# A change to a kernel

A Trainium2 kernel in Tile for eight cores. Each change is traced through the code before it is run; then its result is given, and at the end why.

## The inputs

From the reference program:

~~~python
D_MODEL = 1024
BATCH = 1
SEQ = 512
DEPTH = 2
N_MIXERS = 2
N_NSA_LAYERS = (DEPTH + 1) // 2
N_FOX_LAYERS = DEPTH // 2
HEAD_DIM = 64
N_HEADS = D_MODEL // HEAD_DIM
HQ = N_HEADS * HEAD_DIM
NSA_GROUPS = 4
NSA_REP = N_HEADS // NSA_GROUPS
NSA_KV = NSA_GROUPS * HEAD_DIM
CMP_LEN = 32
CMP_STRIDE = 16
SEL_LEN = 64
N_SEL = 16
WINDOW = 512
PHI_HIDDEN = 256
Q_CHUNK = 64
N_BRANCH = 3
NSA_PROJ = HQ + 6 * NSA_KV + N_BRANCH * N_HEADS
FORCE_SCORE = 1e4
FOX_BLOCK = 128
FOX_PROJ = 3 * HQ + N_HEADS
D_FF = 2816
CONV_WIDTH = 3
ROPE_THETA = 10000.0
ALPHA = (2 * DEPTH) ** 0.25
BETA = (8 * DEPTH) ** -0.25
LN_EPS = 1e-5
kernel_name = "nsa_fox_interleaved_deepnorm_convffn"
_drawn_inputs = setup_float32
def setup_float32(seed: int = 0) -> dict:
    key = jax.random.key(0)
    ks = jax.random.split(key, 24)
    nrm = jax.random.normal
    f32 = jnp.float32
    NA, NF = N_NSA_LAYERS, N_FOX_LAYERS
    return {
        "x": nrm(ks[0], (BATCH, SEQ, D_MODEL), f32),
        "nsa_w_in": nrm(ks[1], (NA, D_MODEL, NSA_PROJ), f32) * D_MODEL ** -0.5,
        "nsa_b_gate": nrm(ks[2], (NA, N_BRANCH * N_HEADS), f32) * 0.1,
        "nsa_pe": nrm(ks[3], (NA, CMP_LEN, HEAD_DIM), f32) * 0.1,
        "nsa_phik_w1": nrm(ks[4], (NA, CMP_LEN * HEAD_DIM, PHI_HIDDEN), f32) * (CMP_LEN * HEAD_DIM) ** -0.5,
        "nsa_phik_b1": nrm(ks[5], (NA, PHI_HIDDEN), f32) * 0.02,
        "nsa_phik_w2": nrm(ks[6], (NA, PHI_HIDDEN, HEAD_DIM), f32) * PHI_HIDDEN ** -0.5,
        "nsa_phiv_w1": nrm(ks[7], (NA, CMP_LEN * HEAD_DIM, PHI_HIDDEN), f32) * (CMP_LEN * HEAD_DIM) ** -0.5,
        "nsa_phiv_b1": nrm(ks[8], (NA, PHI_HIDDEN), f32) * 0.02,
        "nsa_phiv_w2": nrm(ks[9], (NA, PHI_HIDDEN, HEAD_DIM), f32) * PHI_HIDDEN ** -0.5,
        "nsa_w_o": nrm(ks[10], (NA, HQ, D_MODEL), f32) * HQ ** -0.5 * BETA,
        "fox_w_in": nrm(ks[11], (NF, D_MODEL, FOX_PROJ), f32) * D_MODEL ** -0.5,
        "fox_b_f": jax.random.uniform(ks[12], (NF, N_HEADS), f32, 1.0, 5.0),
        "fox_w_o": nrm(ks[13], (NF, HQ, D_MODEL), f32) * HQ ** -0.5 * BETA,
        "ffn_w_up": nrm(ks[14], (DEPTH, D_MODEL, 2 * D_FF), f32) * D_MODEL ** -0.5,
        "ffn_conv_w": nrm(ks[15], (DEPTH, CONV_WIDTH, 2 * D_FF), f32) * CONV_WIDTH ** -0.5,
        "ffn_conv_b": nrm(ks[16], (DEPTH, 2 * D_FF), f32) * 0.02,
        "ffn_w_down": nrm(ks[17], (DEPTH, D_FF, D_MODEL), f32) * D_FF ** -0.5 * BETA,
        "ln1_g": 1.0 + nrm(ks[18], (DEPTH, D_MODEL), f32) * 0.02,
        "ln1_b": nrm(ks[19], (DEPTH, D_MODEL), f32) * 0.02,
        "ln2_g": 1.0 + nrm(ks[20], (DEPTH, D_MODEL), f32) * 0.02,
        "ln2_b": nrm(ks[21], (DEPTH, D_MODEL), f32) * 0.02,
    }
def setup_float32(seed=0):
    import zlib
    import numpy as np
    out = dict(_drawn_inputs(seed))
    spreads = {}
    factors = {'nsa_b_gate': 8.0,
     'nsa_pe': 5.609,
     'nsa_phik_w1': 2.995,
     'nsa_phik_b1': 58.251,
     'nsa_phik_w2': 2.926,
     'nsa_phiv_b1': 8.0,
     'ffn_conv_b': 6.115}
    for name, (base, spread) in spreads.items():
        noise = np.random.default_rng([zlib.crc32(name.encode()), seed]).standard_normal(out[name].shape)
        drawn = base * np.exp(spread * noise) if base else spread * noise
        out[name] = __import__('jax').numpy.asarray(drawn.astype(out[name].dtype))
    for name, factor in factors.items():
        out[name] = (out[name] * factor).astype(out[name].dtype)
    return out
def setup_inputs():
    return {k: jnp.asarray(v).astype(jnp.bfloat16) for k, v in setup_float32(0).items()}
~~~

## The kernel

This version passes the check below. Parts that the changes do not touch are left out, as marked.

~~~python
import numpy as np
import ml_dtypes
import concourse.bass as bass
from concourse import mybir
BF = mybir.dt.bfloat16
F32 = mybir.dt.float32
I32 = mybir.dt.int32
ACT = mybir.ActivationFunctionType
ALU = mybir.AluOpType
AX = mybir.AxisListType.X
GROUPS = [list(range(8))]
ALPHA = 4.0 ** 0.25
NEG = -1.0e30
PARTS = [(0, 256), (256, 256)]
# ... lines 15 to 17 left out
def _consts():
    q = np.arange(128)
    ident = np.eye(128, dtype=np.float32)
    mask = np.where(q[None, :] > q[:, None], NEG, 0.0).astype(np.float32)
    rot = np.zeros((128, 128), np.float32)
    for m in range(128):
        if m % 64 < 32:
            rot[m + 32, m] = -1.0
        else:
            rot[m - 32, m] = 1.0
    inv = 10000.0 ** (-np.arange(0, 64, 2, dtype=np.float64) / 64)
    ang = np.arange(512)[None, :] * np.tile(inv, 4)[:, None]
    cm = np.zeros((128, 4, 32), np.float32)
    for i in range(4):
# ... lines 32 to 45 stand in the diff
    cdram = nc.inline_tensor(_consts(), name="consts")
    W = [n // 8 for _, n in PARTS]
    with tc.sbuf_pool(name="c", bufs=1) as cp, tc.sbuf_pool(name="wk", bufs=2) as wk, \
            tc.psum_pool(name="big", bufs=5) as pbig, tc.psum_pool(name="acc", bufs=1) as pacc, \
            tc.psum_pool(name="sm", bufs=2) as psm:
        def t1(shape, dt, name, tag=None):
            return cp.tile(shape, dt, name=name, tag=tag or name)
        hist, paced = [], []
        def load(o, i):
            d = SY.dma_start(out=o, in_=i)
            if paced and len(hist) >= DEPTH:
                tc.add_manual_dep(d.ins, hist[-DEPTH].ins.name,
# ... lines 58 to 64 stand in the diff
        ident = cst[:, 0:128]
        mask = cst[:, 128:256]
        rot = cst[:, 256:384]
        cos = cst[:, 384:896]
# ... lines 69 to 96 stand in the diff
        rows = t1([68, 128], BF, "rows")
        G.dma_start(out=rows[64:66, :], in_=ins["nsa_phik_b1"][0].rearrange("(c p) -> c p", p=128))
        G.dma_start(out=rows[66:68, :], in_=ins["nsa_phiv_b1"][0].rearrange("(c p) -> c p", p=128))
        for n, nm in enumerate(["ln1_g", "ln1_b", "ln2_g", "ln2_b"]):
            G.dma_start(out=rows[16 * n:16 * n + 16, :], in_=ins[nm].rearrange("l (m p) -> (l m) p", p=128))
        w2k = t1([128, 2, 128], BF, "w2k")
        w2v = t1([128, 2, 64], BF, "w2v")
# ... lines 104 to 109 stand in the diff
                        in_=ins["ffn_conv_w"][:, :, bass.ds(pid * 352 + 2816 * hf, 352)].rearrange("l t n -> (l t) n"))
            G.dma_start(out=cvr[8 * hf + 6:8 * hf + 8, :], in_=ins["ffn_conv_b"][:, bass.ds(pid * 352 + 2816 * hf, 352)])
        G.dma_start(out=bg[:, 6:8], in_=ins["fox_b_f"][0:1, bass.ds(pid * 2, 2)])
        wo = [t1([128, 8, 1024], BF, "wo0"), None]
# ... lines 114 to 116 left out
        fq = t1([128, 8, 128], BF, "fq")
        fk = t1([128, 8, 128], BF, "fk")
        fv = t1([128, 8, 130], BF, "fv")
        def load_wo(l):
            src = (ins["nsa_w_o"] if l == 0 else ins["fox_w_o"])[0].rearrange("(k p) n -> p k n", p=128)
            if l == 1:
                wo[1] = t1([128, 8, 1024], BF, "wo1", "A")
            for q in range(8):
                load(wo[l][:, q], src[:, q])
        def load_up(l):
            src = ins["ffn_w_up"][l].rearrange("(k p) n -> p k n", p=128)
            for q in range(2):
                for hf in range(2):
                    load(wup[l][:, 4 * q:4 * q + 4, hf, :], src[:, 4 * q:4 * q + 4, bass.ds(pid * 352 + 2816 * hf, 352)])
        def load_dn(l):
            src = ins["ffn_w_down"][l]
            for c in range(3):
                kk = 128 if c < 2 else 96
                load(wdn[l][0:kk, c, :], src[bass.ds(pid * 352 + 128 * c, kk), :])
# ... lines 136 to 139 left out
        load(fq[:], fin[:, :, bass.ds(pid * 128, 128)])
        load(fk[:], fin[:, :, bass.ds(pid * 128 + 1024, 128)])
        load(fv[:, :, 0:128], fin[:, :, bass.ds(pid * 128 + 2048, 128)])
        load(fv[:, :, 128:130], fin[:, :, bass.ds(pid * 2 + 3072, 2)])
        avg = t1([128, 128], BF, "avg")
# ... lines 145 to 152 stand in the diff
                px = psm.tile([128, 4, 128], BF, tag="s", name="px")
                for m in range(4):
                    T.transpose(px[:, m, :], xn[:, i, 128 * (4 * hh + m):128 * (4 * hh + m) + 128], ident)
                eng = V.tensor_copy if hh == 0 else S.copy
                eng(xT[:, 4 * hh:4 * hh + 4, 128 * i:128 * i + 128], px[:])
        par = t1([128, 68], F32, "par")
        peT = t1([128, 32], F32, "peT")
        cv = t1([128, 3, 16], F32, "cv")
        def par_prep():
            pt = psm.tile([128, 512], BF, tag="s", name="pt")
            T.transpose(pt[:, 0:68], rows[:, :], ident[0:68, 0:68])
# ... lines 164 to 169 stand in the diff
        def cv_prep():
            for c in range(3):
                kk = 128 if c < 2 else 96
                pt3 = psm.tile([128, 512], BF, tag="s", name="pt3")
                T.transpose(pt3[0:kk, 0:16], cvr[:, 128 * c:128 * c + kk], ident[0:16, 0:16])
                V.tensor_copy(cv[0:kk, c, :], pt3[0:kk, 0:16])
        def lnp(n, l):
            return par[:, 16 * n + 8 * l:16 * n + 8 * l + 8]
        def exchange(dst, src, stream, shared, **pat):
            with tc.collective(replica_groups=GROUPS, shared_outs=[shared], sems=1, stream=stream) as cc:
                (recv,) = cc.sems
# ... lines 181 to 197 stand in the diff
                T.matmul(ps[h][:, 0:n].rearrange("p (j q) -> p j q", q=128), negm[:, h:h + 1].broadcast_to([128, 128]),
                         ident.unsqueeze(1).broadcast_to([128, i + 1, 128]), start=True, stop=False)
            for j in range(i + 1):
                for h in range(2):
                    T.matmul(ps[h][:, 128 * j:128 * j + 128], kd[HS[h], 128 * j:128 * j + 128],
                             qT[HS[h], 128 * i:128 * i + 128], start=False, stop=False)
            pp = []
# ... lines 205 to 216 stand in the diff
            p, (t0, n) = next((k, pn) for k, pn in enumerate(PARTS) if pn[0] <= 128 * i < pn[0] + pn[1])
# ... lines 218 to 229 stand in the diff
            sm = wk.tile([128, 6, w], F32, tag="sm", name="sm")
            mu, v, y, yy, t = (sm[:, k] for k in range(5))
            S.activation(v, st[:, 0], ACT.Square)
            V.tensor_copy(mu, st[:, 0])
            V.scalar_tensor_tensor(v, st[:, 1], 1e-5, v, ALU.add, ALU.subtract)
# ... lines 235 to 242 left out
            V.scalar_tensor_tensor(y, t, 5.0, y, ALU.add, ALU.mult)
            V.tensor_tensor(z[:], z[:], y.unsqueeze(1).broadcast_to([128, 8, w]), ALU.mult)
            xo = t1([128, 8, w], F32, "xo_" + name)
            xb = wk.tile([128, 8, w], BF, tag="xb", name="xb")
            V.tensor_tensor(xb[:], z[:], b.unsqueeze(2).broadcast_to([128, 8, w]), ALU.add)
# ... lines 248 to 259 stand in the diff
                G.memset(ev[:, :, 0:2], 0.0)
            else:
                G.tensor_copy(ev[:, :, 0:2], prev[:, :, -2:])
            exchange(ev[:, :, 2:2 + n].rearrange("p m (r t) -> p m r t", r=8), xb[:], f"s{p}", ev[:, :, 2:2 + n],
                     repeat="R p m t -> S p m R t")
        def up(l, p, c, ev):
            t0, n = PARTS[p]
# ... lines 267 to 285 left out
        def down(l, p, gg):
            t0, n = PARTS[p]
            w = W[p]
            yp = wk.tile([128, 8, 8, w], BF, tag=f"yp{p}", name="yp", bufs=1)
            for q in range(4):
# ... lines 291 to 295 left out
                        T.matmul(ps[:, mm, :], wdn[l][0:kk, c, 128 * m:128 * m + 128], gg[c][0:kk], start=c == 0, stop=c == 2)
                (S.copy if q % 2 == 0 else V.tensor_copy)(
                    yp[:, :, 2 * q:2 * q + 2, :].rearrange("p s m t -> p m s t"), ps[:].rearrange("p m (s t) -> p m s t", s=8))
            rv = wk.tile([128, 8, 8, w], BF, tag=f"yr{p}", name="yr", bufs=1)
# ... lines 300 to 310 stand in the diff
                T.matmul(ps[:], w[:, m, :], xT[:, m], start=m == 0, stop=m == 7)
            return ps
        qT = t1([128, 512], BF, "qT")
        qr = t1([128, 512], BF, "qr")
        kT = t1([128, 512], BF, "kT")
        ks2 = t1([128, 512], BF, "ks2")
        kw2 = t1([128, 512], BF, "kw2")
        def rope(src):
            pr = pbig.tile([128, 512], F32, tag="b", name="pr")
            T.matmul(pr[:], rot, src[:], start=True, stop=True)
            a = wk.tile([128, 512], BF, tag="ra", name="ra", bufs=1)
            V.tensor_tensor(a[:], src[:], cos, ALU.mult)
# ... lines 323 to 328 stand in the diff
        V.tensor_tensor(qr[:], a[:], c[:], ALU.add)
        a, c = rope(kT)
        for lo in (0, 64):
# ... lines 332 to 402 stand in the diff
            S.activation(sc[:], sc[:], ACT.Exp, scale=0.125)
# ... lines 404 to 423 stand in the diff
                    for j in range(i + 1):
                        T.matmul(po[:, h, b, :], pps[b][h][:, 128 * j:128 * j + 128], vv[:, j, b, :], start=j == 0, stop=j == i)
            cf = wk.tile([128, 2, 2], F32, tag="cf", name="cf")
            V.reciprocal(cf[:], po[:, :, :, 64])
            V.tensor_tensor(cf[:], cf[:], gate[:, i, :].rearrange("p (h b) -> p h b", h=2)[:, :, 1:3], ALU.mult)
            ow = wk.tile([128, 2, 2, 64], F32, tag="ow", name="ow")
            V.tensor_tensor(ow[:], po[:, :, :, 0:64], cf[:].unsqueeze(3).broadcast_to([128, 2, 2, 64]), ALU.mult)
            ob = wk.tile([128, 2, 64], F32, tag="ob", name="ob", bufs=4)
            V.tensor_tensor(ob[:], ow[:, :, 0], ow[:, :, 1], ALU.add)
            return ob
        def nsa_out(i, oT, ob):
            oc = wk.tile([128, 2, 64], BF, tag="oc", name="oc")
            V.tensor_tensor(oc[:], ob[:], ocm[:, i], ALU.add)
# ... lines 437 to 443 stand in the diff
            fst["qF"] = [t1([128, 512], BF, f"qF{h}") for h in range(2)]
            fst["kF"] = [t1([128, 512], BF, f"kF{h}") for h in range(2)]
# ... lines 446 to 463 stand in the diff
                for m in range(8):
                    T.matmul(pz[:, i, :], ev[:, m, 2 + 128 * i:130 + 128 * i], fv[:, m, 128:130], start=m == 0, stop=False)
                T.matmul(pz[:, i, :], onesr[:], bg[:, 6:8], start=False, stop=True)
            fz = wk.tile([128, 6, k, 2], F32, tag="fz", name="fz")
            z, e, y, ey, nn, dd = (fz[:, j] for j in range(6))
# ... lines 469 to 471 left out
            V.scalar_tensor_tensor(y, e, -3.28, e, ALU.add, ALU.mult)
            V.tensor_scalar(y, y, -0.3035, None, ALU.mult)
            S.activation(ey, y, ACT.Exp)
            V.scalar_tensor_tensor(nn, e, 1.0, ey, ALU.add, ALU.subtract)
            V.scalar_tensor_tensor(dd, e, 1.0, ey, ALU.add, ALU.add)
# ... lines 477 to 511 stand in the diff
            for h in range(2):
                ps = pbig.tile([128, 512], F32, tag="b", name="ps1")
# ... lines 514 to 519 stand in the diff
                (V.tensor_copy if h else S.copy)(qF[h][64:65, 128 * i:128 * i + 128], pm[32 * h:32 * h + 1, :])
        def fox_exps(i):
            n = 128 * (i + 1)
            qF, kF = fst["qF"], fst["kF"]
            pp = []
            for h in range(2):
                ps = pbig.tile([128, 512], F32, tag="b", name="ps2")
                for j in range(i + 1):
                    T.matmul(ps[:, 128 * j:128 * j + 128], kF[h][:, 128 * j:128 * j + 128],
                             qF[h][:, 128 * i:128 * i + 128], start=j == 0, stop=False)
                T.matmul(ps[:, 128 * i:n], mask, ident, start=False, stop=True)
                e = wk.tile([128, 512], BF, tag="pp", name="pp", bufs=8)
# ... lines 532 to 538 stand in the diff
                for j in range(i + 1):
                    T.matmul(po[:, h, :], pp[h][:, 128 * j:128 * j + 128], vf[:, j, h, :], start=j == 0, stop=j == i)
            cf = wk.tile([128, 2], F32, tag="cff", name="cff")
# ... lines 542 to 548 stand in the diff
            return rv
        def evs(l, tag):
            return [t1([128, 8, n + 2], BF, f"ev{l}{tag}{p}", f"ev{tag}{p}") for p, (t0, n) in enumerate(PARTS)]
        def new_o(l):
            return [t1([128, 8, W[p]], BF, f"oT{l}{p}", f"oT{p}") for p in range(2)]
        def store(p, xb):
            t0, n = PARTS[p]
            w = W[p]
            pf = psm.tile([128, 2, 128], BF, tag="s", name="pf")
            for m in range(8):
                T.transpose(pf[32 * (m // 2):32 * (m // 2) + w, m % 2, :], xb[:, m, :], ident)
            of = wk.tile([128, 256], BF, tag="of", name="of")
            V.tensor_copy(of[:], pf[:].rearrange("p a d -> p (a d)"))
            fa = t1([128, 8, 256], BF, f"fa{p}", "BA"[p])
            exchange(fa[:], of[:], f"s{p}", fa[:], repeat="R p f -> S p R f")
            for mm in range(4):
# ... lines 565 to 639 stand in the diff
~~~

## The check

Each version is built for the chip and then run in the instruction-level simulator with its race detector on. The run must end, and the outputs must be finite and agree with the reference within bounds. A version can fail by a data race, a semaphore race, a deadlock, NaN or inf, wrong values, a read of memory that it has not written, or a refusal by the build. The simulator fills memory that was never written with NaN and refuses most reads of bytes that still belong to an earlier tile. Tile gives a tile its slot at its first write; tiles of one tag take their slots in the order in which the code first writes them, while other ready work may be reordered; a deadlock over slots is found when the kernel is built. The race detector takes semaphore waits and drains, with what follows from them, as order. Queue order serves between TensorE's matmuls and transposes, except in the row-tile case below; on another engine it does not order a compute instruction's write after an earlier compute instruction's read, whatever the distance. It also counts as data races, when nothing orders them, two engines on one PSUM bank and 32-partition quadrant, reads included; two matmuls from different row tiles of one tiling mode into one bank and quadrant; and two Pool instructions in which different Q7 cores both read or both write the same 16 partitions, the cores being counted from each operand's start partition. A wait on an engine's compute instruction covers its earlier compute instructions. Most reads of SBUF or PSUM bytes last written under another tensor's name are refused, padding included.

## Change 1, to the kernel above

~~~diff
--- before.py
+++ after.py
@@ -32,14 +32,18 @@
         for b in range(32):
             cm[:, i, b] = np.where((b < 31) & (16 * b + 31 <= 128 * i + q), 0.0, NEG)
     triu = np.where(q[None, :] >= q[:, None], 1.0, 0.0).astype(np.float32)
-    sel = np.zeros((128, 2, 128), np.float32)
-    sel[0:2, 0, :] = 1.0
-    sel[2:4, 1, :] = 1.0
-    parts = [ident, mask, rot, np.cos(ang), np.sin(ang), cm.reshape(128, 128), triu, sel.reshape(128, 256)]
+    parts = [ident, mask, rot, np.cos(ang), np.sin(ang), cm.reshape(128, 128), triu]
     return np.concatenate(parts, axis=1).astype(ml_dtypes.bfloat16)
 def kernel(tc, ins, outs):
     nc = tc.nc
-    V, S, T, G, SY = nc.vector, nc.scalar, nc.tensor, nc.gpsimd, nc.sync
+    V, S, G, SY = nc.vector, nc.scalar, nc.gpsimd, nc.sync
+    class T:
+        @staticmethod
+        def matmul(*a, **k):
+            return tc.keep_in_program_order(nc.tensor.matmul(*a, **k))
+        @staticmethod
+        def transpose(*a, **k):
+            return tc.keep_in_program_order(nc.tensor.transpose(*a, **k))
     out = outs[0][0]
     pid = nc.partition_id()
     grp = pid // 2
@@ -58,7 +62,7 @@
                                   mybir.DependencyInfo(mybir.DependencyClass.Sync, mybir.DependencyReason.DATA), reason="pace loads")
             hist.append(d)
         xn = t1([128, 4, 1024], BF, "xn", "B")
-        cst = t1([128, 1920], BF, "cst")
+        cst = t1([128, 1664], BF, "cst")
         SY.dma_start(out=cst[:, 0:128], in_=cdram[:, 0:128])
         for i in range(4):
             SY.dma_start(out=xn[:, i, :], in_=ins["x"][0, 128 * i:128 * i + 128, :])
@@ -69,28 +73,25 @@
         sin = cst[:, 896:1408]
         cmask = cst[:, 1408:1536].rearrange("p (i b) -> p i b", i=4)
         triu_b = cst[:, 1536:1664]
-        sel = cst[:, 1664:1920].rearrange("p (h q) -> p h q", h=2)
         win = ins["nsa_w_in"][0].rearrange("(k p) n -> p k n", p=128)
         wq = t1([128, 8, 128], BF, "wq")
         wk2 = t1([128, 8, 128], BF, "wk2")
         wv = t1([128, 8, 134], BF, "wv")
         wc = t1([128, 8, 128], BF, "wc")
+        load(wc[:, :, 0:64], win[:, :, bass.ds(grp * 64 + 1024, 64)])
+        load(wc[:, :, 64:128], win[:, :, bass.ds(grp * 64 + 1280, 64)])
         SY.dma_start(out=wq[:], in_=win[:, :, bass.ds(pid * 128, 128)])
-        load(cst[:, 128:1920], cdram[:, 128:1920])
         load(wk2[:, :, 0:64], win[:, :, bass.ds(grp * 64 + 1536, 64)])
         load(wk2[:, :, 64:128], win[:, :, bass.ds(grp * 64 + 2048, 64)])
-        load(wv[:, :, 0:64], win[:, :, bass.ds(grp * 64 + 1792, 64)])
-        load(wv[:, :, 64:128], win[:, :, bass.ds(grp * 64 + 2304, 64)])
-        load(wv[:, :, 128:134], win[:, :, bass.ds(pid * 6 + 2560, 6)])
-        load(wc[:, :, 0:64], win[:, :, bass.ds(grp * 64 + 1024, 64)])
-        load(wc[:, :, 64:128], win[:, :, bass.ds(grp * 64 + 1280, 64)])
+        load(cst[:, 128:1664], cdram[:, 128:1664])
         w1 = t1([128, 32, 256], BF, "w1", "A")
-        for q in range(2):
-            lo = 16 * q
-            for hv, nm in ((0, "nsa_phik_w1"), (64, "nsa_phiv_w1")):
+        for hv, nm in ((0, "nsa_phik_w1"), (64, "nsa_phiv_w1")):
+            for lo in (0, 16):
                 load(w1[hv:hv + 64, lo:lo + 16], ins[nm][0].rearrange("(l d) h -> d l h", d=64)[:, lo:lo + 16])
-        bg = t1([1, 8], BF, "bg")
-        G.dma_start(out=bg[:, 0:6], in_=ins["nsa_b_gate"][0:1, bass.ds(pid * 6, 6)])
+            if hv == 0:
+                load(wv[:, :, 0:64], win[:, :, bass.ds(grp * 64 + 1792, 64)])
+                load(wv[:, :, 64:128], win[:, :, bass.ds(grp * 64 + 2304, 64)])
+                load(wv[:, :, 128:134], win[:, :, bass.ds(pid * 6 + 2560, 6)])
         pe2 = t1([32, 128], BF, "pe2")
         for j in range(2):
             G.dma_start(out=pe2[:, 64 * j:64 * j + 64], in_=ins["nsa_pe"][0])
@@ -104,6 +105,8 @@
         for j in range(2):
             G.dma_start(out=w2k[:, :, 64 * j:64 * j + 64], in_=ins["nsa_phik_w2"][0].rearrange("(c p) d -> p c d", p=128))
         G.dma_start(out=w2v[:], in_=ins["nsa_phiv_w2"][0].rearrange("(c p) d -> p c d", p=128))
+        bg = t1([1, 8], BF, "bg")
+        G.dma_start(out=bg[:, 0:6], in_=ins["nsa_b_gate"][0:1, bass.ds(pid * 6, 6)])
         cvr = t1([16, 352], BF, "cvr")
         for hf in range(2):
             G.dma_start(out=cvr[8 * hf:8 * hf + 6, :],
@@ -145,8 +148,8 @@
         V.memset(avg[:], 1.0 / 1024)
         onesr = t1([1, 128], BF, "onesr")
         V.memset(onesr[:], 1.0)
-        ones32 = t1([128, 128], F32, "ones32")
-        V.memset(ones32[:], 1.0)
+        onesb = t1([128, 128], BF, "onesb")
+        V.memset(onesb[:], 1.0)
         xT = t1([128, 8, 512], BF, "xT", "D")
         for i in range(4):
             for hh in range(2):
@@ -164,6 +167,7 @@
             V.tensor_copy(par[:], pt[:, 0:68])
             for k in (0, 32):
                 V.tensor_scalar(par[:, k:k + 16], par[:, k:k + 16], 0.375, None, ALU.mult)
+        def pe_prep():
             pt2 = psm.tile([128, 512], BF, tag="s", name="pt2")
             T.transpose(pt2[:, 0:32], pe2[:, :], ident[0:32, 0:32])
             V.tensor_copy(peT[:], pt2[:, 0:32])
@@ -181,17 +185,15 @@
                 n = cc.remote_dma_broadcast_einops(dst, src, remote_sem=recv, **pat)
                 cc.wait_inc(recv, n, acquire=[shared])
         HS = [slice(0, 64), slice(64, 128)]
-        def row_max(qT, kd, i, negm, extra):
+        def row_max(qT, kd, i, negm):
             n = 128 * (i + 1)
             ps = [pbig.tile([128, 512], F32, tag="b", name="ps1") for _ in range(2)]
             for h in range(2):
                 T.matmul(ps[h][:, 0:n], qT[HS[h], 128 * i:128 * i + 128], kd[HS[h], 0:n], start=True, stop=False)
             for h in range(2):
-                if extra is not None:
-                    T.matmul(ps[h][:, 0:n], sel[0:4, h, :], extra[:, 0:n], start=False, stop=False)
                 T.matmul(ps[h][:, 128 * i:n], ident, mask, start=False, stop=True)
                 V.tensor_reduce(negm[:, h:h + 1], ps[h][:, 0:n], AX, ALU.max, negate=True)
-        def exps(qT, kd, i, negm, bias):
+        def exps(qT, kd, i, negm):
             n = 128 * (i + 1)
             ps = [pbig.tile([128, 512], F32, tag="b", name="ps2") for _ in range(2)]
             for h in range(2):
@@ -205,12 +207,7 @@
             for h in range(2):
                 T.matmul(ps[h][:, 128 * i:n], mask, ident, start=False, stop=True)
                 e = wk.tile([128, 512], BF, tag="pp", name="pp", bufs=8)
-                if bias is None:
-                    S.activation(e[:, 0:n], ps[h][:, 0:n], ACT.Exp, scale=0.125)
-                else:
-                    for j in range(i + 1):
-                        S.activation(e[:, 128 * j:128 * j + 128], ps[h][:, 128 * j:128 * j + 128], ACT.Exp,
-                                     scale=0.125, bias=bias[:, j, h:h + 1])
+                S.activation(e[:, 0:n], ps[h][:, 0:n], ACT.Exp, scale=0.125)
                 pp.append(e)
             return pp
         def put_o(oT, oc, i):
@@ -218,12 +215,15 @@
             pot = psm.tile([128, 128], BF, tag="s", name="pot")
             T.transpose(pot[:], oc[:].rearrange("p h d -> p (h d)"), ident)
             S.copy(oT[p][:].rearrange("p s t -> p (s t)")[:, 128 * i - t0:128 * i - t0 + 128], pot[:])
-        def ln(ps, res, g, b, w, name, want_f32=True):
+        def ln_sum(ps, res, w):
             z = wk.tile([128, 8, w], F32, tag="z", name="z")
             V.scalar_tensor_tensor(z[:], res, ALPHA, ps, ALU.mult, ALU.add)
-            zz = wk.tile([128, 8, 2, w], BF, tag="zz", name="zz", bufs=1)
+            zz = wk.tile([128, 8, 2, w], BF, tag="zz", name="zz")
             S.activation(zz[:, :, 1, :], z[:], ACT.Square)
             V.tensor_copy(zz[:, :, 0, :], z[:])
+            return z, zz
+        def ln(zs, g, b, w, name, want_f32=True):
+            z, zz = zs
             st = psm.tile([128, 2, w], F32, tag="s", name="st")
             for m in range(8):
                 T.matmul(st[:], avg[:], zz[:, m], start=m == 0, stop=m == 7)
@@ -248,12 +248,12 @@
             if want_f32:
                 G.tensor_tensor(xo[:], z[:], b.unsqueeze(2).broadcast_to([128, 8, w]), ALU.add)
             return xo, xb
-        def wo_ln(l, p, rv, res):
+        def wo_sum(l, p, rv, res):
             ps = pacc.tile([128, 8, W[p]], F32, tag="a", name="psy")
             for m in range(8):
                 for r in range(8):
                     T.matmul(ps[:, m, :], wo[l][:, r, 128 * m:128 * m + 128], rv[:, r, :], start=r == 0, stop=r == 7)
-            return ln(ps[:], res, lnp(0, l), lnp(1, l), W[p], f"a{p}")
+            return ln_sum(ps[:], res, W[p])
         def gather(p, xb, ev, prev):
             t0, n = PARTS[p]
             if prev is None:
@@ -300,11 +300,11 @@
             exchange(rv[:].rearrange("p r m t -> p r (m t)"), yp[:].rearrange("p s m t -> p s (m t)"), f"s{p}", rv[:],
                      rearrange="R p S t -> S p R t")
             return rv
-        def down_sum(p, rv):
+        def down_sum(p, rv, res):
             ps = pacc.tile([128, 8, W[p]], F32, tag="a", name="pss")
             for r in range(8):
                 T.matmul(ps[:], ident, rv[:, r], start=r == 0, stop=r == 7)
-            return ps
+            return ln_sum(ps[:], res, W[p])
         def proj(w, name):
             ps = pbig.tile([128, 512], F32, tag="b", name=name)
             for m in range(8):
@@ -323,6 +323,14 @@
             c = wk.tile([128, 512], BF, tag="rc", name="rc", bufs=1)
             V.tensor_tensor(c[:], pr[:], sin, ALU.mult)
             return a, c
+        kcT = t1([128, 512], BF, "kcT")
+        S.copy(kcT[:], proj(wc, "pc")[:])
+        pe_prep()
+        blk = t1([128, 32, 31], BF, "blk")
+        kv = kcT[:].rearrange("p (b l) -> p l b", l=16)
+        for l1 in range(2):
+            V.tensor_tensor(blk[:, 16 * l1:16 * l1 + 16, :], kv[:, :, l1:l1 + 31],
+                            peT[:, 16 * l1:16 * l1 + 16].unsqueeze(2).broadcast_to([128, 16, 31]), ALU.add)
         S.copy(qT[:], proj(wq, "pq")[:])
         S.copy(kT[:], proj(wk2, "pk")[:])
         a, c = rope(qT)
@@ -332,71 +340,66 @@
             V.tensor_tensor(ks2[lo:lo + 64], a[0:64], c[0:64], ALU.add)
             V.tensor_tensor(kw2[lo:lo + 64], a[64:128], c[64:128], ALU.add)
         vv = t1([128, 4, 2, 65], BF, "vv")
+        gate = t1([128, 4, 6], F32, "gate")
         V.memset(vv[:, :, :, 64:65], 1.0)
-        gate = t1([128, 4, 6], F32, "gate")
-        for i in range(4):
+        def vproj(i):
             pv = psm.tile([128, 134], F32, tag="s", name="pv")
             for m in range(8):
                 T.matmul(pv[:], xT[:, m, 128 * i:128 * i + 128], wv[:, m, :], start=m == 0, stop=False)
             T.matmul(pv[:, 128:134], onesr[:], bg[:, 0:6], start=False, stop=True)
             S.copy(vv[:, i, :, 0:64], pv[:, 0:128].rearrange("p (b d) -> p b d", b=2))
             S.activation(gate[:, i, :], pv[:, 128:134], ACT.Tanh, scale=0.5)
-        V.tensor_scalar(gate[:], gate[:], 0.5, 0.5, ALU.mult, ALU.add)
-        par_prep()
-        kcT = t1([128, 512], BF, "kcT")
-        S.copy(kcT[:], proj(wc, "pc")[:])
-        blk = t1([128, 32, 31], BF, "blk")
-        kv = kcT[:].rearrange("p (b l) -> p l b", l=16)
-        for l1 in range(2):
-            V.tensor_tensor(blk[:, 16 * l1:16 * l1 + 16, :], kv[:, :, l1:l1 + 31],
-                            peT[:, 16 * l1:16 * l1 + 16].unsqueeze(2).broadcast_to([128, 16, 31]), ALU.add)
+            V.tensor_scalar(gate[:, i], gate[:, i], 0.5, 0.5, ALU.mult, ALU.add)
         xres = []
         for p, (t0, n) in enumerate(PARTS):
             xres.append(t1([128, 8, W[p]], F32, f"xres{p}"))
             V.tensor_copy(xres[p][:], xT[:, :, bass.ds(pid * W[p] + t0, W[p])])
         ocm = t1([128, 4, 2, 64], F32, "ocm")
-        def compress():
-            hT = t1([128, 2, 2, 32], F32, "hT")
-            V.memset(hT[:, :, :, 31:32], 0.0)
-            for kvi in range(2):
-                ph = pacc.tile([128, 2, 32], F32, tag="a", name="ph")
-                rs = slice(64 * kvi, 64 * kvi + 64)
+        hT = t1([128, 2, 2, 32], F32, "hT")
+        u = t1([128, 2, 2, 32], F32, "u")
+        hg = t1([128, 2, 2, 2, 32], BF, "hg")
+        V.memset(hT[:, :, :, 31:32], 0.0)
+        kcm = t1([128, 32], BF, "kcm")
+        vcm = t1([64, 2, 64], BF, "vcm")
+        V.memset(vcm[:], 0.0)
+        sc = t1([128, 2, 4, 32], F32, "sc")
+        cmx = t1([128, 2, 4], F32, "cmx")
+        pcx = t1([128, 4, 2, 32], BF, "pcx")
+        pcT = t1([64, 4, 128], BF, "pcT")
+        def cmp_hidden(kvi):
+            ph = pacc.tile([128, 2, 32], F32, tag="a", name="ph")
+            rs = slice(64 * kvi, 64 * kvi + 64)
+            for l in range(32):
                 for hc in range(2):
-                    for l in range(32):
-                        T.matmul(ph[:, hc, 0:31], w1[rs, l, 128 * hc:128 * hc + 128], blk[rs, l, :], start=l == 0, stop=l == 31)
-                V.tensor_tensor(hT[:, kvi, :, 0:31], ph[:, :, 0:31],
-                                par[:, 64 + 2 * kvi:66 + 2 * kvi].unsqueeze(2).broadcast_to([128, 2, 31]), ALU.add)
-            load_wo(1)
-            load_up(1)
-            load_dn(1)
-            u = t1([128, 2, 2, 32], F32, "u")
-            V.tensor_tensor(u[:], hT[:], hT[:], ALU.mult)
-            V.tensor_scalar(u[:], u[:], 0.044715, 1.0, ALU.mult, ALU.add)
-            V.tensor_tensor(u[:], u[:], hT[:], ALU.mult)
-            S.activation(u[:], u[:], ACT.Tanh, scale=0.7978845608028654)
-            V.tensor_scalar(hT[:], hT[:], 0.5, None, ALU.mult)
-            hg = t1([128, 2, 2, 2, 32], BF, "hg")
-            for j in range(2):
-                V.scalar_tensor_tensor(hg[:, :, :, j, :], u[:], 1.0, hT[:], ALU.add, ALU.mult)
+                    T.matmul(ph[:, hc, 0:31], w1[rs, l, 128 * hc:128 * hc + 128], blk[rs, l, :],
+                             start=l == 0 and hc == 0, stop=l == 31 and hc == 1)
+            h, v = hT[:, kvi], u[:, kvi]
+            V.tensor_tensor(h[:, :, 0:31], ph[:, :, 0:31],
+                            par[:, 64 + 2 * kvi:66 + 2 * kvi].unsqueeze(2).broadcast_to([128, 2, 31]), ALU.add)
+            V.tensor_tensor(v, h, h, ALU.mult)
+            V.tensor_scalar(v, v, 0.044715, 1.0, ALU.mult, ALU.add)
+            V.tensor_tensor(v, v, h, ALU.mult)
+            S.activation(v, v, ACT.Tanh, scale=0.7978845608028654)
+            V.tensor_scalar(h, h, 0.5, None, ALU.mult)
+            for j in range(2 if kvi else 1):
+                V.scalar_tensor_tensor(hg[:, kvi, :, j, :], v, 1.0, h, ALU.add, ALU.mult)
+        def cmp_k():
             pkc = pacc.tile([128, 32], F32, tag="a", name="pkc")
             for hc in range(2):
                 T.matmul(pkc[:], w2k[:, hc, :], hg[:, 0, hc, 0, :], start=hc == 0, stop=hc == 1)
-            kcm = t1([128, 32], BF, "kcm")
             V.tensor_copy(kcm[:], pkc[:])
+        def cmp_v():
             pvc = pacc.tile([64, 64], F32, tag="a", name="pvc")
             for hc in range(2):
                 T.matmul(pvc[:], hg[:, 1, hc].rearrange("p a b -> p (a b)"), w2v[:, hc, :], start=hc == 0, stop=hc == 1)
-            vcm = t1([64, 2, 64], BF, "vcm")
-            V.memset(vcm[:], 0.0)
             for h in range(2):
                 V.tensor_copy(vcm[32 * h:32 * h + 32, h, :], pvc[32 * h:32 * h + 32, :])
-            sc = t1([128, 2, 4, 32], F32, "sc")
+        def cmp_score():
             for h in range(2):
                 pcs = pacc.tile([128, 4, 32], F32, tag="a", name="pcs")
                 for i in range(4):
                     T.matmul(pcs[:, i, :], qT[64 * h:64 * h + 64, 128 * i:128 * i + 128], kcm[64 * h:64 * h + 64, :], start=True, stop=True)
                 V.tensor_tensor(sc[:, h], pcs[:], cmask, ALU.add)
-            cmx = t1([128, 2, 4], F32, "cmx")
             V.tensor_reduce(cmx[:], sc[:], AX, ALU.max)
             V.tensor_scalar(cmx[:], cmx[:], -1.0e20, None, ALU.max)
             V.tensor_tensor(sc[:], sc[:], cmx[:].unsqueeze(3).broadcast_to([128, 2, 4, 32]), ALU.subtract)
@@ -404,20 +407,20 @@
             V.tensor_reduce(cmx[:], sc[:], AX, ALU.add)
             V.tensor_scalar(cmx[:], cmx[:], 1e-30, None, ALU.max)
             V.reciprocal(cmx[:], cmx[:])
+        def cmp_weights():
             V.tensor_tensor(cmx[:], cmx[:], gate[:].rearrange("p i (h b) -> p h i b", h=2)[:, :, :, 0], ALU.mult)
-            pcx = t1([128, 4, 2, 32], BF, "pcx")
             V.tensor_tensor(pcx[:].rearrange("p i h b -> p h i b"), sc[:], cmx[:].unsqueeze(3).broadcast_to([128, 2, 4, 32]), ALU.mult)
             ppc = pacc.tile([64, 4, 128], BF, tag="a", name="ppc")
             for i in range(4):
                 T.transpose(ppc[:, i, :], pcx[:, i].rearrange("p h b -> p (h b)"), ident)
-            pcT = t1([64, 4, 128], BF, "pcT")
             S.copy(pcT[:], ppc[:])
+        def cmp_out():
             poc = pacc.tile([128, 4, 2, 64], F32, tag="a", name="poc")
             for i in range(4):
                 T.matmul(poc[:, i], pcT[:, i, :], vcm[:], start=True, stop=True)
             S.copy(ocm[:], poc[:])
         negm = t1([128, 4, 2, 2], BF, "negm")
-        def nsa_pv(i, oT, pps):
+        def nsa_pv(i, pps):
             po = psm.tile([128, 2, 2, 65], F32, tag="s", name="po")
             for b in range(2):
                 for h in range(2):
@@ -437,7 +440,7 @@
             put_o(oT, oc, i)
         fst = {}
         def fox_start():
-            fst["lf"] = t1([128, 4, 2], F32, "lf")
+            fst["lf"] = t1([128, 4, 2, 2], BF, "lf")
             fst["vf"] = t1([128, 4, 2, 65], BF, "vf")
             V.memset(fst["vf"][:, :, :, 64:65], 1.0)
             fst["ncum"] = t1([128, 4, 2], F32, "ncum")
@@ -446,18 +449,16 @@
             for h in range(2):
                 G.memset(fst["qF"][h][64:128, :], 0.0)
                 G.memset(fst["kF"][h][64:128, :], 0.0)
-                G.memset(fst["qF"][h][96:99, :], 1.0)
+                G.memset(fst["qF"][h][96:98, :], 1.0)
                 G.memset(fst["kF"][h][64:65, :], 1.0)
             fst["negf"] = t1([128, 4, 2, 32], BF, "negf")
             G.memset(fst["negf"][:], 0.0)
             fst["nhl"] = t1([128, 4, 2, 32], BF, "nhl")
             G.memset(fst["nhl"][:], 0.0)
-            fst["triu"] = t1([128, 128], F32, "triu32")
-            V.tensor_copy(fst["triu"][:], triu_b)
-        def fox_proj(p, ev):
+        def fox_gate(p, ev):
             t0, n = PARTS[p]
             i0, i1 = t0 // 128, (t0 + n) // 128
-            lf, vf, ncum = fst["lf"], fst["vf"], fst["ncum"]
+            lf = fst["lf"]
             k = i1 - i0
             pz = psm.tile([128, k, 2], F32, tag="s", name="pz")
             for i in range(k):
@@ -477,35 +478,45 @@
             V.reciprocal(dd, dd)
             V.scalar_tensor_tensor(nn, nn, 2.0, dd, ALU.mult, ALU.mult)
             V.scalar_tensor_tensor(y, z, 0.0, y, ALU.min, ALU.subtract)
-            V.tensor_tensor(lf[:, i0:i1, :], nn, y, ALU.subtract)
-            for w, dst, nm in ((fk, fst["kF"], "pkf"), (fq, fst["qF"], "pqf")):
+            V.tensor_tensor(lf[:, i0:i1, :, 0], nn, y, ALU.subtract)
+            V.tensor_tensor(nn, nn, y, ALU.subtract)
+            V.tensor_tensor(lf[:, i0:i1, :, 1], nn, lf[:, i0:i1, :, 0], ALU.subtract)
+        def fox_qk(p, ev, which):
+            t0, n = PARTS[p]
+            for w, dst, nm in (((fk, fst["kF"], "pkf"), (fq, fst["qF"], "pqf"))[which],):
                 ps = pbig.tile([128, 512], F32, tag="b", name=nm)
                 for m in range(8):
                     T.matmul(ps[:, 0:n], w[:, m, :], ev[:, m, 2:2 + n], start=m == 0, stop=m == 7)
                 S.copy(dst[0][0:64, t0:t0 + n], ps[0:64, 0:n])
                 V.tensor_copy(dst[1][0:64, t0:t0 + n], ps[64:128, 0:n])
-            pcu = psm.tile([128, k, 2], F32, tag="s", name="pcu")
+        def fox_cum(p):
+            t0, n = PARTS[p]
+            i0, i1 = t0 // 128, (t0 + n) // 128
+            k = i1 - i0
+            lf, ncum = fst["lf"], fst["ncum"]
+            pcu = psm.tile([128, k, 2, 2], F32, tag="s", name="pcu")
             for j in range(i0, i1):
                 for jj in range(j + 1):
-                    T.matmul(pcu[:, j - i0, :], (fst["triu"] if jj == j else ones32)[:], lf[:, jj, :], start=jj == 0, stop=jj == j)
-            V.tensor_copy(ncum[:, i0:i1], pcu[:])
+                    T.matmul(pcu[:, j - i0], triu_b if jj == j else onesb[:], lf[:, jj], start=jj == 0, stop=jj == j)
+            V.tensor_reduce(ncum[:, i0:i1], pcu[:], AX, ALU.add)
             nhl = fst["nhl"]
-            cum = wk.tile([128, 2, k, 2], F32, tag="cum", name="cum")
             V.tensor_scalar(nhl[:, i0:i1, :, 0], ncum[:, i0:i1], 8.0, None, ALU.mult)
-            V.scalar_tensor_tensor(cum[:, 0], ncum[:, i0:i1], 8.0, nhl[:, i0:i1, :, 0], ALU.mult, ALU.subtract)
-            V.tensor_copy(nhl[:, i0:i1, :, 1], cum[:, 0])
-            V.tensor_tensor(nhl[:, i0:i1, :, 2], cum[:, 0], nhl[:, i0:i1, :, 1], ALU.subtract)
+            V.scalar_tensor_tensor(nhl[:, i0:i1, :, 1], ncum[:, i0:i1], 8.0, nhl[:, i0:i1, :, 0], ALU.mult, ALU.subtract)
+        def fox_bias(p):
+            t0, n = PARTS[p]
+            i0, k = t0 // 128, n // 128
+            nhl = fst["nhl"]
             pnt = psm.tile([64, 512], BF, tag="s", name="pnt")
             for j in range(k):
                 T.transpose(pnt[:, 128 * j:128 * j + 128], nhl[:, i0 + j].rearrange("p h s -> p (h s)"), ident)
             for h in range(2):
-                (V.tensor_copy if h else S.copy)(fst["kF"][h][96:99, t0:t0 + n], pnt[32 * h:32 * h + 3, 0:n])
-            for i in range(i0, i1):
-                pv = psm.tile([128, 128], F32, tag="s", name="pvf")
-                lo = 2 + 128 * (i - i0)
-                for m in range(8):
-                    T.matmul(pv[:], ev[:, m, lo:lo + 128], fv[:, m, 0:128], start=m == 0, stop=m == 7)
-                S.copy(vf[:, i, :, 0:64], pv[:].rearrange("p (b d) -> p b d", b=2))
+                (V.tensor_copy if h else S.copy)(fst["kF"][h][96:98, t0:t0 + n], pnt[32 * h:32 * h + 2, 0:n])
+        def fox_v(p, i, ev):
+            pv = psm.tile([128, 128], F32, tag="s", name="pvf")
+            lo = 2 + 128 * i - PARTS[p][0]
+            for m in range(8):
+                T.matmul(pv[:], ev[:, m, lo:lo + 128], fv[:, m, 0:128], start=m == 0, stop=m == 7)
+            S.copy(fst["vf"][:, i, :, 0:64], pv[:].rearrange("p (b d) -> p b d", b=2))
         def fox_max(i):
             n = 128 * (i + 1)
             qF, kF, negf = fst["qF"], fst["kF"], fst["negf"]
@@ -514,6 +525,8 @@
                 T.matmul(ps[:, 0:n], qF[h][:, 128 * i:128 * i + 128], kF[h][:, 0:n], start=True, stop=False)
                 T.matmul(ps[:, 128 * i:n], ident, mask, start=False, stop=True)
                 V.tensor_reduce(negf[:, i, h, 0:1], ps[:, 0:n], AX, ALU.max, negate=True)
+        def fox_neg(i):
+            qF, negf = fst["qF"], fst["negf"]
             pm = psm.tile([64, 128], BF, tag="s", name="pm")
             T.transpose(pm[:], negf[:, i].rearrange("p h s -> p (h s)"), ident)
             for h in range(2):
@@ -532,7 +545,7 @@
                 S.activation(e[:, 0:n], ps[:, 0:n], ACT.Exp, scale=0.125)
                 pp.append(e)
             return pp
-        def fox_out(i, oT, pp):
+        def fox_pv(i, pp):
             vf = fst["vf"]
             po = psm.tile([128, 2, 65], F32, tag="s", name="pof")
             for h in range(2):
@@ -542,7 +555,7 @@
             V.reciprocal(cf[:], po[:, :, 64])
             oc = wk.tile([128, 2, 64], BF, tag="oc", name="ocf")
             V.tensor_tensor(oc[:], po[:, :, 0:64], cf[:].unsqueeze(2).broadcast_to([128, 2, 64]), ALU.mult)
-            put_o(oT, oc, i)
+            return oc
         def send_o(p, oT):
             rv = wk.tile([128, 8, W[p]], BF, tag=f"rv{p}", name="rv", bufs=1)
             exchange(rv[:], oT[p][:], f"s{p}", rv[:], rearrange="R p S t -> S p R t")
@@ -565,75 +578,132 @@
                 eng = SY if mm % 2 == 0 else S
                 eng.dma_start(out=out[t0:t0 + n, 256 * mm:256 * mm + 256].rearrange("(r t) d -> t r d", r=8), in_=fa[32 * mm:32 * mm + w])
         A, B = 0, 1
-        res = [x[:] for x in xres]
-        for l in range(2):
-            oT = new_o(l)
+        kds = [ks2, kw2]
+        its = [(i, b) for i in range(4) for b in range(2)]
+        pps, obs = {}, {}
+        def rm(k):
+            i, b = its[k]
+            row_max(qr, kds[b], i, negm[:, i, b, :])
+        def ex(k):
+            i, b = its[k]
+            pps[its[k]] = exps(qr, kds[b], i, negm[:, i, b, :])
+        def pv(i):
+            obs[i] = nsa_pv(i, [pps[i, 0], pps[i, 1]])
+        def start_ffn(l, rvA, res, last):
             e1 = evs(l, "a")
-            if l == 0:
-                its = [(i, b) for i in range(4) for b in range(2)]
-                kds = [ks2, kw2]
-                pps, obs = {}, {}
-                rm = lambda k: row_max(qr, kds[its[k][1]], its[k][0], negm[:, its[k][0], its[k][1], :], None)
-                rm(0)
-                rm(1)
-                for k, (i, b) in enumerate(its):
-                    pps[i, b] = exps(qr, kds[b], i, negm[:, i, b, :], None)
-                    if k + 2 < 8:
-                        rm(k + 2)
-                    if k == 1:
-                        with tc.high_priority():
-                            compress()
-                    if b == 1:
-                        obs[i] = nsa_pv(i, oT, [pps[i, 0], pps[i, 1]])
-                        if i == 1:
-                            nsa_out(0, oT, obs[0])
-                            nsa_out(1, oT, obs[1])
-                            rvA = send_o(A, oT)
-                        elif i == 2:
-                            nsa_out(2, oT, obs[2])
-                nsa_last = lambda: nsa_out(3, oT, obs[3])
-            else:
-                fox_start()
-                fox_proj(A, e2[A])
-                fox_max(0)
-                fox_max(1)
-                p0 = fox_exps(0)
-                p1 = fox_exps(1)
-                fox_out(0, oT, p0)
-                fox_out(1, oT, p1)
-                rvA = send_o(A, oT)
-                fox_proj(B, e2[B])
-                fox_max(2)
-                fox_max(3)
-                p2 = fox_exps(2)
-                p3 = fox_exps(3)
-                fox_out(2, oT, p2)
-                nsa_last = lambda: fox_out(3, oT, p3)
-            x1A, xbA = wo_ln(l, A, rvA, res[A])
+            zA = wo_sum(l, A, rvA, res[A])
+            oB = last[0]()
+            x1A, xbA = ln(zA, lnp(0, l), lnp(1, l), W[A], "a0")
             gather(A, xbA, e1[A], None)
-            nsa_last()
+            last[1](oB)
+            rvB = send_o(B, oT)
             if l == 0:
                 cv_prep()
-            rvB = send_o(B, oT)
-            gA = [up(l, A, 0, e1[A])]
-            x1B, xbB = wo_ln(l, B, rvB, res[B])
+            zB = wo_sum(l, B, rvB, res[B])
+            x1B, xbB = ln(zB, lnp(0, l), lnp(1, l), W[B], "a1")
             gather(B, xbB, e1[B], e1[A])
-            gA.append(up(l, A, 1, e1[A]))
-            gA.append(up(l, A, 2, e1[A]))
-            rvA = down(l, A, gA)
-            gB = [up(l, B, c, e1[B]) for c in range(3)]
-            psdA = down_sum(A, rvA)
-            rvB = down(l, B, gB)
-            x2A, xbA = ln(psdA[:], x1A[:], lnp(2, l), lnp(3, l), W[A], f"b{A}", l == 0)
-            if l == 0:
-                e2 = evs(l, "b")
-                gather(A, xbA, e2[A], None)
-            else:
-                store(A, xbA)
-            psdB = down_sum(B, rvB)
-            x2B, xbB = ln(psdB[:], x1B[:], lnp(2, l), lnp(3, l), W[B], f"b{B}", l == 0)
-            if l == 0:
-                gather(B, xbB, e2[B], e2[A])
-            else:
-                store(B, xbB)
-            res = [x2A[:], x2B[:]]
+            return e1, [x1A, x1B]
+        def ffn(l, e1, x1):
+            gA = [up(l, A, c, e1[A]) for c in range(3)]
+            gB = [up(l, B, 0, e1[B])]
+            yA = down(l, A, gA)
+            gB += [up(l, B, c, e1[B]) for c in (1, 2)]
+            zA = down_sum(A, yA, x1[A][:])
+            outA = ln(zA, lnp(2, l), lnp(3, l), W[A], "b0", l == 0)
+            yB = down(l, B, gB)
+            return outA, yB
+        oT = new_o(0)
+        rm(0)
+        rm(1)
+        par_prep()
+        cmp_hidden(0)
+        ex(0)
+        ex(1)
+        rm(2)
+        vproj(0)
+        vproj(1)
+        rm(3)
+        cmp_k()
+        ex(2)
+        cmp_score()
+        cmp_hidden(1)
+        load_wo(1)
+        load_up(1)
+        load_dn(1)
+        vproj(2)
+        vproj(3)
+        ex(3)
+        pv(0)
+        rm(4)
+        cmp_v()
+        rm(5)
+        pv(1)
+        cmp_weights()
+        ex(4)
+        ex(5)
+        cmp_out()
+        rm(6)
+        for i in range(2):
+            nsa_out(i, oT, obs[i])
+        rvA = send_o(A, oT)
+        rm(7)
+        pv(2)
+        ex(6)
+        ex(7)
+        def b_last():
+            pv(3)
+        def b_out(_):
+            nsa_out(2, oT, obs[2])
+            nsa_out(3, oT, obs[3])
+        e1, x1 = start_ffn(0, rvA, [x[:] for x in xres], (b_last, b_out))
+        fox_start()
+        (x2A, xbA), yB = ffn(0, e1, x1)
+        e2 = evs(0, "b")
+        gather(A, xbA, e2[A], None)
+        fox_gate(A, e2[A])
+        fox_qk(A, e2[A], 0)
+        fox_qk(A, e2[A], 1)
+        zB = down_sum(B, yB, x1[B][:])
+        x2B, xbB = ln(zB, lnp(2, 0), lnp(3, 0), W[B], "b1")
+        gather(B, xbB, e2[B], e2[A])
+        oT = new_o(1)
+        fox_v(A, 0, e2[A])
+        fox_cum(A)
+        fox_v(A, 1, e2[A])
+        fox_bias(A)
+        fox_max(0)
+        fox_max(1)
+        fox_neg(0)
+        p0 = fox_exps(0)
+        fox_neg(1)
+        p1 = fox_exps(1)
+        o0 = fox_pv(0, p0)
+        fox_gate(B, e2[B])
+        put_o(oT, o0, 0)
+        o1 = fox_pv(1, p1)
+        fox_qk(B, e2[B], 0)
+        put_o(oT, o1, 1)
+        rvA = send_o(A, oT)
+        fox_qk(B, e2[B], 1)
+        fox_v(B, 2, e2[B])
+        fox_cum(B)
+        fox_v(B, 3, e2[B])
+        fox_bias(B)
+        fox_max(2)
+        fox_max(3)
+        fox_neg(2)
+        p2 = fox_exps(2)
+        fox_neg(3)
+        p3 = fox_exps(3)
+        def f_last():
+            o2 = fox_pv(2, p2)
+            return o2, fox_pv(3, p3)
+        def f_out(o):
+            put_o(oT, o[0], 2)
+            put_o(oT, o[1], 3)
+        e1, x1 = start_ffn(1, rvA, [x2A[:], x2B[:]], (f_last, f_out))
+        (_, xbA), yB = ffn(1, e1, x1)
+        store(A, xbA)
+        zB = down_sum(B, yB, x1[B][:])
+        _, xbB = ln(zB, lnp(2, 1), lnp(3, 1), W[B], "b1", False)
+        store(B, xbB)
~~~

### Trace

1. Hunks in order.
- `_consts` drops `sel`; `cst` shrinks from 1920 to 1664 columns. `T` becomes a class passing each matmul and transpose through `tc.keep_in_program_order`.
- Loads move: `wc` first, `wv` between the two `w1` halves, `bg` later.
- `ones32` (F32) becomes `onesb` (BF); `pe_prep` splits off `par_prep`; `row_max` and `exps` lose their extra arguments.
- `ln` is split into `ln_sum` and `ln`; `zz` goes from 1 to 2 buffers.
- `kcT` and `blk` move before rope; `vproj` becomes a function; `compress` becomes six functions, with a new start flag on `ph`.
- Fox: `lf` is a BF high/low pair, the cumulative bias has two terms instead of three, and functions are split.
- The main sequence is unrolled by hand.

2. Constants: 128+128+128+512+512+128+128 = 1664, and `triu_b` is 1536:1664. `cst[:, 0:128]` and `cst[:, 128:1664]` together load every column. No printed line still names `sel`, `ones32` or `fst["triu"]`.

3. Moved reads. Does `blk` read `peT` before it is written? `pe_prep()` precedes it, and `pe2` and `ident` are loaded earlier. `par[:, 64 + ...]` is read in `cmp_hidden`; `par_prep()` stands just before `cmp_hidden(0)`. `bg` is filled at 0:6 and then 6:8, both before `vproj(0)`.

4. `ph` in `cmp_hidden`: the loop is now l outer, hc inner, with `start=l == 0 and hc == 0`. Trip l=0, hc=0 clears the bank's bits and writes columns 0:31. Trip l=0, hc=1 has no start. Does it add to stale data? The Trainium skill's PSUM page says that a first matmul clears bits over the whole 2 KiB bank in its quadrants, and that a later one overwrites where the bit is clear. Output is 128 partitions, so all four quadrants are cleared, and columns 32:63 are overwritten. Trip l=1 adds to both; l=31 ends both. A start on hc=1 would have lost hc=0's sum; the flag avoids it. Column 31 of each half is never written, and `ph[:, :, 0:31]` does not read it.

5. `hT[:, kvi]` has 32 columns; number 31 comes from `V.memset(hT[:, :, :, 31:32], 0.0)`. For kvi=0 only j=0 of `hg` is written, and `cmp_k` reads `hg[:, 0, hc, 0, :]`. For kvi=1 both j are written before `cmp_v` reads all 64 columns.

6. Order of the compressed branch: `cmp_k` before `cmp_score`; `vproj(0..3)` before `cmp_weights` reads all of `gate`; `cmp_v` before `cmp_out`; `cmp_out` before `nsa_out(0)`. `pv(0)` and `pv(1)` need `vv` blocks 0 and 1, written by `vproj(0)` and `vproj(1)`. `pv(2)` and `pv(3)` follow `vproj(3)`.

7. Can program order on TensorE close a cycle over slots? Tag "b" has 5. `rm(0)`, `rm(1)` hold 4; `ex(0)` needs 2, so one must come from `rm(0)`, freed by its reduce, which needs only earlier matmuls. Tag "a" has one: each of `ph`, `pkc`, `pcs`, `pvc`, `ppc`, `poc`, `psy`, `pss` is evacuated by an operation that depends on no later matmul or transpose. Tag "s" tiles are read out in the function that makes them.

8. SBUF tags. "pp" has 8: `ex(0)` to `ex(3)` fill exactly 8; `pv(0)` and `pv(1)` come before `ex(4)`, freeing all. `ex(4)`, `ex(5)` take 4, `pv(2)` frees them, and `ex(6)`, `ex(7)` take 4 until `pv(3)`. Fox peaks at 4. "ob" has 4 for four blocks. "oc" has 2: `o2` and `o3` are both live, and `o0`, `o1` have been put out earlier. "z" and "zz" have 2, and each pair is consumed by `ln` before a third is made.

9. Tag "A": `w1`, `wo1`, `fa1`. `load_wo(1)` now follows `cmp_hidden(1)`, the last reader of `w1`. `load_up(1)` precedes `vproj(2)`, which reads `xT` (tag "D"). If `wup[1]` shares that tag (its allocation is left out), its DMA waits for the release of `xT`; `vproj` needs only `wv` and `xT`, loaded earlier, so nothing loops back.

10. `ffn` now runs `up(l, B, 0)` before `down(l, A, gA)`. The tiles inside `up` are left out, so their slots cannot be counted. Matmuls of `down` depend on the `gA` tiles, complete by then.

11. `lf` pair: `lf0` is bf16 of nn−y, `nn` is overwritten after that read, and `lf1` is nn−`lf0`. `pcu` is [128,k,2,2]; the operands `triu_b`, `onesb`, `lf` are all bf16. For B, j=3 runs jj 0 to 3, start at 0, in its own columns after j=2 is finished. The reduce over the last axis gives [128,k,2] in F32. A two-term pair carries about 16 bits; with 8·cum near 1000 the error is of order 0.01, times 0.125 about 0.001 in the exponent.

12. Rows 96:98 of `qF` hold 1.0; rows 96:98 of `kF` hold the two terms; row 98 stays 0 in both. Does a maximum see the row of its own negative? `fox_neg(0)` writes row 64 of columns 0:128 only after `fox_max(0)`, and `fox_max(1)` reads columns 128:256, still zero. `fox_v(B, 2)`: lo = 2+256−256 = 2; i=3 gives 130. These match the halo layout.

13. Exchanges: each stream keeps its order (send, gather, down, then gather in layer 0 and store in layer 1). TensorE stalls on B's gather (`fox_gate(B)`) before `put_o(oT, o0, 0)`, but that gather needs only `xbB`, made earlier on every core. `start_ffn` reads the current `oT`: rebinding to `new_o(1)` comes after the first call has returned.

14. Residuals: `x1[A][:]` and `x1[B][:]` go into `down_sum`; layer 1 gets `x2A[:]`, `x2B[:]`. `xo_a0` of layer 1 waits for layer 0's last read in `down_sum(A)`, which precedes it. SBUF: `zz` adds 1 KiB, while `cst`, `onesb` and `triu32` give back 512+256+512 bytes.

15. Weighing: no fault follows from the printed lines. The riskiest new access is the hc=1 group of `ph` opened without start, closed by `start=l == 0 and hc == 0` clearing the bank first. What remains open is slots in `up` under forced TensorE order. The forecast is a pass.

Verdict before the run: it passes the check (chance of passing: 82 in 100).

### Result

The version passed the check.

## Why change 1 passed

A near version read memory that it had not written, or went out of bounds:

~~~text
concourse.bass_interp.WorkerFailure: Worker process crashed during simulation: 1 (exit code 1), 2 (exit code 1), 3 (exit code 1), 4 (exit code 1), 5 (exit code 1), 6 (exit code 1), 7 (exit code 1), 8 (exit code 1)
Worker 1 raised RuntimeError: Attempt to read data for sbuf tensor par_246 (id: 31) accessed memory that's uninitialized
(The other workers' errors are in this exception's `raised`, and on stderr.)
~~~

From that version to this one:

~~~diff
--- before.py
+++ after.py
@@ -616,7 +616,7 @@
         rm(0)
         rm(1)
+        par_prep()
         cmp_hidden(0)
         ex(0)
-        par_prep()
         ex(1)
         rm(2)
~~~

The riskiest change is the split of `compress` into hand-placed functions. `cmp_hidden(0)` adds `par[:, 64 + 2 * kvi:66 + 2 * kvi]` to `ph`, and the only printed writer of columns 64:68 of `par` is `V.tensor_copy(par[:], pt[:, 0:68])` in `par_prep`. Formerly `par_prep()` ran before `compress()` was even defined. Now only its place in the main sequence matters: `rm(1)`, `par_prep()`, `cmp_hidden(0)`. Tile's dependencies follow the accesses in the order in which the code makes them, so the read gets its edge from the earlier write.

The near version differs only in that `par_prep()` stands after `ex(0)`, two calls later. There the read of columns 64:66 has no earlier writer to wait for. The later write can at most be ordered behind that read and cannot feed it. Its message fits: "sbuf tensor par_246" and "accessed memory that's uninitialized". The message does not name the reading instruction; by the printed code the add in `cmp_hidden(0)` is the only read of `par` that this move puts ahead of `par_prep()`, since `ex(0)` does not read `par`.

The deciding rule is that the writer must precede the reader in traced order. It comes from the code and from the check's refusal of unwritten reads.

On a chip. No chip run of this version is shown, and a pass in the simulator leaves that open.

The trace in hindsight. Step 3 decided it: "`par_prep()` stands just before `cmp_hidden(0)`" is the one placement in which the near version differs. Recounted: 1664 constant columns, 8 "pp" slots filled by four `exps` calls, 5 "b" slots, 1 KiB more for `zz` against 1280 bytes returned. Step 9's "`vproj` needs only `wv` and `xT`" is false in detail, since `vproj` also reads `onesr` and `bg`; both are written earlier, so its conclusion stands. Step 9, on whether `wup[1]` shares the tag of `xT`, and step 10, on the tiles inside `up`, rested on left-out lines; step 11's size for the cumulative bias was an estimate. The pass settles these for the simulator: no slot deadlock was found, and the two-term bias stays within the check's bounds.

To carry over. When a change cuts one block into functions and reorders the calls by hand, find for each tile that a moved function reads the call that writes it, and check that this call comes earlier in the traced sequence.
